# A change to a kernel

A Trainium2 kernel in raw Bass. Each change is traced through the code before it is run; then its result is given, and at the end why.

## The inputs

From the reference program:

~~~python
D_MODEL = 1024
BATCH = 1
SEQ = 1024
DEPTH = 1
MIX_WIDTH = D_MODEL
RWKV_WIDTH = MIX_WIDTH // 2
RWKV_HEAD_DIM = 64
RWKV_HEADS = RWKV_WIDTH // RWKV_HEAD_DIM
RWKV_DECAY_LORA = 64
RWKV_AAA_LORA = 64
RWKV_GATE_LORA = 128
RWKV_GN_EPS = 64e-5
GLA_WIDTH = MIX_WIDTH - RWKV_WIDTH
GLA_HEADS = 4
GLA_DV = GLA_WIDTH // GLA_HEADS
GLA_DK = GLA_DV // 2
GLA_KEY_WIDTH = GLA_HEADS * GLA_DK
GLA_GATE_LORA = 16
GLA_GATE_TEMP = 16.0
GLA_CHUNK = 64
CONV_WIDTH = 3
PLE_DIM = 256
D_FF = -(-8 * D_MODEL // (3 * 256)) * 256
NORM_EPS = 1e-6
RWKV_SPLITS = (RWKV_WIDTH, 2 * RWKV_WIDTH, 3 * RWKV_WIDTH,
               3 * RWKV_WIDTH + 2 * RWKV_DECAY_LORA,
               3 * RWKV_WIDTH + 2 * RWKV_DECAY_LORA + RWKV_AAA_LORA)
RWKV_IN_WIDTH = RWKV_SPLITS[-1] + RWKV_GATE_LORA
GLA_SPLITS = (2 * GLA_KEY_WIDTH + GLA_WIDTH, 2 * GLA_KEY_WIDTH + 2 * GLA_WIDTH)
GLA_IN_WIDTH = GLA_SPLITS[-1] + 2 * GLA_GATE_LORA
IN_WIDTH = RWKV_IN_WIDTH + GLA_IN_WIDTH
GRID_W = 64
def setup_inputs(seed=0):
    out = dict(first_inputs(seed))
    for name, value in second_inputs(seed + 1).items():
        if name != "x":
            out[name + "_2"] = value
    return out
def setup_inputs(seed=0):
    import zlib
    import numpy as np
    out = dict(_drawn_inputs(seed))
    spreads = {}
    factors = {'rwkv_ln_b': 5.857,
     'gla_a_up': 3.0,
     'ple_gate_b': 8.0,
     'ctx_2': 6.264,
     'c_ctx_2': 3.003,
     'b_ada_2': 3.407,
     'norm1_g_2': 8.0,
     'norm2_g_2': 22.074,
     'dw_bias_2': 36.919,
     'conv_ln_g_2': 51.803,
     'conv_ln_b_2': 47.371,
     'rpb_2': 25.1,
     'final_g_2': 21.769}
    for name, (base, spread) in spreads.items():
        noise = np.random.default_rng([zlib.crc32(name.encode()), seed]).standard_normal(out[name].shape)
        drawn = base * np.exp(spread * noise) if base else spread * noise
        out[name] = __import__('jax').numpy.asarray(drawn.astype(out[name].dtype))
    for name, factor in factors.items():
        out[name] = (out[name] * factor).astype(out[name].dtype)
    return out
~~~

## The kernel

This version passes the check below. Parts that the changes do not touch are left out, as marked.

~~~python
import math
from contextlib import ExitStack
import numpy as np
import concourse.bass as bass
from concourse import mybir
F32 = mybir.dt.float32
F32R = mybir.dt.float32r
ALU = mybir.AluOpType
ACTF = mybir.ActivationFunctionType
AX = mybir.AxisListType
PART = 128
TOK = 1024
HALF = 512
D = 1024
DC = D // PART
CH = 64
NBLK = TOK // PART
# ... lines 18 to 25 left out
DFF = 2816
DFF2 = 4096
CTX = 256
HEADS = 8
GRID = 64
# ... lines 31 to 36 stand in the diff
DECAY = -math.exp(-0.5)
def constants():
    c = {}
    f = np.float32
    c["ident"] = np.eye(PART, dtype=f)
    t = np.arange(PART)
    same = (t[:, None] // CH) == (t[None, :] // CH)
# ... lines 44 to 49 left out
        ps, pq = pos[:, None], pos[None, :]
# ... lines 51 to 83 left out
    tok = np.arange(TOK)
    ch = np.arange(64)
    p = np.where((ch < 32)[:, None], (tok // GRID)[None, :], (tok % GRID)[None, :]).astype(f)
# ... lines 87 to 91 left out
    cs = np.clip(np.arange(GRID) - WIN_C // 2, 0, GRID - WIN_C)
    inside = (np.arange(GRID)[None, :] >= cs[:, None]) & (np.arange(GRID)[None, :] < cs[:, None] + WIN_C)
# ... lines 94 to 98 left out
        self.sem, self.step, self.n, self.at = nc.alloc_semaphore(name), step, 0, {}
    def one(self, *name):
        self.n += 1
        if name:
            self.at[name] = self.n
        return self.sem, self.step
# ... lines 105 to 117 left out
    def wait_ge(self, *marks):
        for counter, n in marks:
            if counter.real and n > self.seen.get(counter, 0):
                self.seen[counter] = n
                self.e.wait_ge(counter.sem, n * counter.step)
# ... lines 123 to 130 left out
def blk(n):
    return slice(n * PART, (n + 1) * PART)
def rep(ap, n):
    return ap.unsqueeze(1).to_broadcast([ap.shape[0], n] + list(ap.shape[1:]))
# ... lines 135 to 138 left out
H01 = [slice(0, 64), slice(64, 128)]
class Columns:
    def __init__(self):
        self.rows, self.at, self.n = [], {}, 0
    def add(self, name, ap2d):
        self.at[name] = self.n
# ... lines 145 to 150 left out
class Kernel:
    def __init__(self, nc, ins, out):
# ... lines 153 to 158 left out
        self.sp = self.engine("sp", nc.sync)
        self.engines = (self.pe, self.act, self.dve, self.pool, self.sp)
        self.t_misc, self.t_h, self.t_st, self.t_in = (self.transfer(n) for n in ("t_misc", "t_h", "t_st", "t_in"))
        self.t_n, self.t_z, self.t_keep = (self.transfer(n) for n in ("t_n", "t_z", "t_keep"))
        self.t_k, self.t_r = ([self.transfer(f"{n}{k}") for k in range(8)] for n in ("t_k", "t_r"))
        self.t_b = [self.transfer(f"t_b{k}") for k in range(4)]
        self.t_lat = [self.transfer(f"t_lat{k}") for k in range(2)]
# ... lines 166 to 171 stand in the diff
        self.ps = nc.alloc_psum_tensor("ps", [PART, 8, HALF], F32)
        self.room, self.made, self.also = 0, 0, {}
        self.dram = {}
        for n, shape in (("h", (NBLK, PART, D)), ("rows", (4, D)), ("la", (NBLK, PART, 512)), ("sg", (2, NBLK + 1, PART, RW)), ("lo", (3, PART, TOK)),
                         ("nd", (2, LANES, PART, CH)), ("zd", (2, 8, 4, 2, 2, 16, 16)), ("v", (PART, 4, TOK)), ("y_gla", (PART, 4, TOK)),
                         ("rpb", (HEADS, RPB_R, GRID, PART))):
            self.dram[n] = nc.dram_tensor(f"{n}_dram", shape, F32, kind="Internal").ap()
# ... lines 179 to 182 left out
    def transfer(self, name):
        t = Count(self.nc, name, 16)
        self.counters.append(t)
        return t
    def sb(self, name, shape, dt=F32):
# ... lines 188 to 191 left out
        t = self.nc.alloc_sbuf_tensor_at(f"{name}_{self.made}", shape, dt, offset=self.base + self.room)
# ... lines 193 to 201 left out
        at = self.cols_at[name] + k
# ... lines 203 to 238 left out
        self.columns, self.cols_at, self.nt = c, c.at, -(-c.n // PART)
# ... lines 240 to 246 left out
        self.rows = sb("rows", [PART, self.nt, PART])
# ... lines 248 to 250 left out
    def plan_block1(self):
# ... lines 252 to 301 left out
        self.rp = sb("b_rp", [HEADS * RPB_R, PART])
# ... lines 303 to 307 left out
        put = self.put
# ... lines 309 to 343 left out
    def put(self, kb, name, shape, dt=F32):
        self.room = self.r0 + int(1024 * kb)
        return self.sb(name, shape, dt)
    def plan_tail(self):
        put, wide, rows = self.put, [PART, DC, TOK], [PART, NBLK, D]
        hf, row = [PART, DC, HALF], [PART, D]
        self.o_w, self.o_wh, self.ys = put(32, "o_w", [PART, DC, D]), put(140, "o_wh", [PART, DC, D], F32R), put(172, "ys_h", wide, F32R)
        self.o_wl, self.ys_l = put(32, "o_wl", [PART, DC, D], F32R), put(0, "ys_l", wide, F32R)
        self.H = put(64, "H", rows)
# ... lines 353 to 365 left out
        self.Yc, self.VVe, self.q, self.qr = put(32, "Yc", [PART, 4, TOK]), put(48, "VVe", [PART, NBLK, RW]), put(64, "q", [PART, 4, TOK]), put(80, "qr", [PART, 4, TOK])
        self.hc = [put(80, "hc_h", [PART, DC, CTX], F32R), put(88, "hc_l", [PART, DC, CTX], F32R)]
        self.cw = [[put(at + 4 * k, "cw", row, dt) for k in range(2)] for at, dt in ((96, F32), (112, F32R), (104, F32R))]
        self.kr, self.cp = put(152, "kr", [PART, 4, TOK]), put(168, "cp", [PART, 4, TOK + TAPS - 1])
        self.glu, self.vcT = put(184.5, "glu", [PART, TOK]), put(201, "vcT", [PART, CTX])
        self.vT = [self.glu, put(188.5, "vT", [PART, TOK])]
        self.kc, self.vc, self.crow, self.swap = put(192.5, "kc", [PART, 4, CTX]), put(196.5, "vc", [PART, 2, RW]), put(192.5, "crow", [PART, 2, D]), put(200.5, "swap", [PART, PART])
# ... lines 373 to 378 stand in the diff
        self.PT, self.ob = put(184, "PT", [PART, 12 * PART]), [put(28 + 2 * k, "ob", [PART, 8, CH]) for k in range(2)]
        self.o2_w, self.o2_h, self.y2_h, self.H2 = put(112, "o2_w", [PART, DC, D]), put(0, "o2_h", [PART, DC, D], F32R), put(64, "y2_h", wide, F32R), put(152, "H2", rows)
        self.o2_l, self.Ya_l, self.Yc_l = put(112, "o2_l", [PART, DC, D], F32R), put(96, "Ya_l", [PART, 4, TOK], F32R), put(32, "Yc_l", [PART, 4, TOK], F32R)
        self.g1_row, self.hs_b, self.g7 = put(144, "g1_row", row), put(148, "hs_b", row), put(200, "g7", row)
# ... lines 383 to 472 left out
    def split_load_sp(self, tag, ring, blocks, j, low=None):
        sp, w = self.sp, blocks[j]
        if j >= 2:
            sp.wait_ge((low or self.dve)[tag, "wl", j - 2])
        kc, m = w.shape[0] // PART, w.shape[1]
        sp.e.dma_start(ring[0][j % 2][:, 0:kc * m].rearrange("p (c n) -> p c n", c=kc), w.rearrange("(c p) n -> p c n", p=PART)) \
            .then_inc(*self.t_w[j % 2].one(tag, "w", j))
    def third_load_sp(self, tag, ring, blocks, j):
        sp, w = self.sp, blocks[j]
        if j >= 3:
            sp.wait_ge(self.pe[tag, j - 3])
        kc, m = w.shape[0] // PART, w.shape[1]
# ... lines 485 to 512 left out
    def split_pe(self, tag, ring, blocks, x, evac, order, ready={}, after={}, low=None):
        pe, ps, begun = self.pe, self.ps, set()
        for j, h in order:
            kc, m = blocks[j].shape[0] // PART, blocks[j].shape[1]
# ... lines 517 to 540 left out
    def rsqrt_dve(self, tag, n, sums, op0, c0, op1=None, c1=None, src=None, dst=None):
# ... lines 542 to 544 left out
        dve.c.tensor_scalar(v, self.ps[:, 4, 0:n] if src is None else src, c0, c1, op0, op1 if op1 is not None else ALU.bypass).then_inc(*dve.one(tag, "v"))
# ... lines 546 to 550 left out
        dve.c.tensor_tensor(y if dst is None else dst, y, t, ALU.mult).then_inc(*dve.one(tag, "y"))
# ... lines 552 to 571 left out
    def setup_sp(self):
        sp = self.sp
        sp.e.dma_start(self.ident[:], self.i["k_ident"]).then_inc(*self.t_misc.one("ident"))
        sp.wait_ge(self.dve["zeroed"])
        for at, k, src in self.columns.rows:
            sp.e.dma_start(self.rows[at % PART:at % PART + k, at // PART, 0:src.shape[1]], src).then_inc(*self.t_misc.one("rows"))
# ... lines 578 to 616 left out
        dve, at = self.dve, self.cols_at["norm_mix_pre"]
# ... lines 618 to 632 left out
    def gla_in_sp(self):
        sp, i, blocks = self.sp, self.i, self.gla_blocks()
# ... lines 635 to 648 left out
        sp.e.dma_start(self.rp[:, 48:48 + RPB_C], i["rpb_2"].rearrange("a h r c -> (a h r) c")).then_inc(*self.t_st.one("rp"))
        for j in range(5, 7):
            self.split_load_sp("g", self.w, blocks, j)
        sp.wait_ge(self.t_st["rp"])
        sp.e.dma_start(self.dram["rpb"].rearrange("h r q c -> (h r) q c"), rep(self.rp[:], GRID)).then_inc(*self.t_h.one("rpb"))
# ... lines 654 to 656 left out
        sp.e.dma_start(self.dram["la"].rearrange("n p c -> p n c"), self.g_la[:]).then_inc(*self.t_misc.one("la"))
# ... lines 658 to 666 left out
        after = {(j, 1): (lambda t=j - 2: decays(t)) for j in range(2, 6)}
        after[0, 1] = lambda: self.over_pe("x", NBLK, self.x_w[0][:].rearrange("p a b -> p (a b)"))
# ... lines 669 to 674 left out
    def gla_in_act(self):
        act, at, blocks = self.act, self.cols_at, self.gla_blocks()
# ... lines 677 to 685 left out
        act.e.activation(two(self.g_inv[:]), self.ps[:, 6:8, :], ACTF.Copy).then_inc(*act.one("x_inv"))
        act.wait_ge(act["cc"])
        hs = (slice(0, NBLK // 2), slice(NBLK // 2, NBLK))
        for j in range(13):
# ... lines 690 to 698 left out
            if j == 4:
                act.c.activation(self.g_qkv[:, 0:2, :], self.g_qkv[:, 0:2, :], ACTF.Copy, scale=CH ** -0.5).then_inc(*act.one())
            if j == 7:
# ... lines 702 to 704 left out
                for n, h in enumerate(hs):
                    act.c.activation(self.g_lb[:, h], self.g_lb[:, h], ACTF.Ln, bias=1.0).then_inc(*act.one("ln", n))
# ... lines 707 to 762 left out
        sp, i, la = self.sp, self.i, self.dram["la"]
# ... lines 764 to 779 left out
        at = self.gla_chunk(u)[d] * CH
# ... lines 781 to 785 left out
    def gla_sums_pe(self, g, pr):
        pe, t = self.pe, g // 2
        pe.wait_ge(self.pool["lal", t])
        for d in range(2):
# ... lines 790 to 795 left out
            pe.e.matmul(self.ps[:, d, :], self.g_lal[t % 2][rows, d, blk(pr)], self.gsum[rows, d, :], start=False, stop=True) \
                .then_inc(*pe.one("g_sum", g, pr, d))
    def gla_scan_pe(self):
        pe, act, dve, ps = self.pe, self.act, self.dve, self.ps
# ... lines 800 to 838 left out
        pe, ps, Kb, Qs = self.pe, self.ps, self.g_Kb[n % 2], self.g_Qs[n % 2]
# ... lines 840 to 862 left out
    def gla_scan_act(self):
        pe, act, dve, ps = self.pe, self.act, self.dve, self.ps
# ... lines 865 to 868 left out
        for b in range(4):
            act.wait_ge(pe["g_VT", b])
            act.e.activation(self.g_VT[:, 2 * b:2 * b + 2].rearrange("p c l v -> p (c l v)"), ps[:, b, :], ACTF.Copy).then_inc(*act.one("g_VT", b))
        act.wait_ge(pe["g_VT", NBLK - 1])
        def exps(g, pr):
            for d in range(2):
                act.wait_ge(pe["g_sum", g, pr, d])
# ... lines 876 to 878 left out
                act.e.activation(self.g_E[g % 2][:, 2 * d + pr].rearrange("p a b -> p (a b)"), ps[:, d, :], ACTF.Exp).then_inc(*act.one("g_E", g, pr, d))
        def keys(n, d):
            act.wait_ge(pe["g_sc", n, d])
            act.e.activation(self.g_KeT[n % 2][:, L[d]], ps[:, 2 + 2 * d:4 + 2 * d, 448:512], ACTF.Copy).then_inc(*act.one("g_KeT", n, d))
        for u in range(-2, NSUB):
# ... lines 884 to 896 left out
            if 0 <= u < NBLK:
                act.wait_ge(pe["g_oo", u])
                for d in range(2):
                    act.e.activation(self.gla_out_of(u, d), self.gla_made(d), ACTF.Copy).then_inc(*act.one("g_o", u))
# ... lines 901 to 909 left out
    def gla_scan_dve(self):
        pe, act, dve, ps = self.pe, self.act, self.dve, self.ps
# ... lines 912 to 917 left out
        def scores(n, d):
# ... lines 919 to 921 left out
            dve.c.tensor_tensor(SM[:], ps[:, 2 + 2 * d:4 + 2 * d, 0:GLEV * CH + 1], rep(self.gmask[:, d], 2), ALU.mult).then_inc(*dve.one("g_sm", n, d))
# ... lines 923 to 996 left out
    def rwkv_in_sp(self):
        sp, i, blocks, sg = self.sp, self.i, self.rwkv_blocks(), self.dram["sg"]
# ... lines 999 to 1001 left out
        sp.e.dma_start(self.dram["y_gla"], self.g_o[:]).then_inc(*self.t_keep.one("y_gla"))
        for dst, src in ((self.r_hsel[:], i["k_head_sel"]), (self.r_aup[:], i["rwkv_a_up"][0]), (self.eye[:], i["k_stack_eye"])):
            sp.e.dma_start(dst, src).then_inc(*self.t_misc.one())
# ... lines 1005 to 1013 left out
        for j in range(15):
# ... lines 1015 to 1017 left out
            if j == 4:
                sp.wait_ge(self.act["r_sglo"])
                sp.e.dma_start(self.dram["lo"][2], self.r_sglo[:]).then_inc(*self.t_st.one("lo"))
            store(self.RJOBS.get((j, 1)))
            if 8 <= j < 12:
                x = j - 8
                sp.wait_ge(self.dve["r_sh", 7 + x])
                sp.e.dma_start(self.dram["v"][:, x, :], self.rkv[:, x, :]).then_inc(*self.t_k[x].one("v", x))
# ... lines 1026 to 1038 left out
        pe, act, dve, ps = self.pe, self.act, self.dve, self.ps
# ... lines 1040 to 1067 left out
        blocks, after = self.rwkv_blocks(), {}
# ... lines 1069 to 1084 left out
        for r, src in enumerate((self.gain[:, 0, :], self.mod[:, 16:24, 0], self.gain[:, 2, :], self.mod[:, 40:48, 0])):
# ... lines 1086 to 1088 left out
    def rwkv_job_act(self, kind, n):
# ... lines 1090 to 1093 left out
        elif kind == "av":
            act.wait_ge(pe["av", n])
            if n == 2:
                act.wait_ge(self.t_st["lo"], dve["k", 0])
            elif n == 3:
                act.wait_ge(dve["r_read", 14], dve["r_sh", 13])
            act.e.activation(two(self.bb[:, n, :]), self.ps[:, 6:8, :], ACTF.Sigmoid, bias=self.col("rwkv_a0", n)).then_inc(*act.one("av", n))
# ... lines 1101 to 1105 left out
        elif kind == "VT":
# ... lines 1107 to 1109 left out
            act.e.activation(self.VT[:, :, n, :], self.ps[:, 6:8, :].rearrange("p b (t c) -> p (b t) c", c=CH), ACTF.Copy).then_inc(*act.one("VT", n))
    def rwkv_in_act(self):
        act, dve, blocks = self.act, self.dve, self.rwkv_blocks()
        act.wait_ge(self.pe["xr", "over"])
        act.e.activation(two(self.r_inv[:]), self.ps[:, 6:8, :], ACTF.Copy).then_inc(*act.one("xr_inv"))
# ... lines 1115 to 1170 left out
    def rwkv_in_dve(self):
# ... lines 1172 to 1179 left out
        for j in range(15):
            dst, mu, rows = self.rwkv_dst(j)
# ... lines 1182 to 1230 left out
    def rwkv_scan_sp(self):
        sp, sg, pe, dve = self.sp, self.dram["sg"], self.pe, self.dve
# ... lines 1233 to 1253 left out
        sp.wait_ge(dve["pr", NSUB - 1])
        for dst, src in ((self.r_hones[:], i["k_head_ones"]), (self.r_hsel2[:], i["k_head_sel"]), (self.r_gup[:], i["rwkv_g_up"][0]),
                         (self.r_sglo2[:], self.dram["lo"][2])):
            sp.e.dma_start(dst, src).then_inc(*self.t_misc.one("ro"))
        sp.e.dma_start(self.r_v[:], self.dram["v"]).then_inc(*self.t_keep.one("v_back"))
        self.meet(sp, "rwkv_scan", self.t_misc["ro"], self.t_keep["v_back"])
    def hb(self, d, b, at=0):
# ... lines 1261 to 1278 left out
    def right_sides_pe(self, u):
        pe, act, dve = self.pe, self.act, self.dve
        tok = [w[0] // CH for w in self.gla_where(u // 2, u % 2)]
# ... lines 1282 to 1290 left out
    def rwkv_scan_pe(self):
        pe, act, dve, ps = self.pe, self.act, self.dve, self.ps
        for u in range(-2, NSUB):
            n, m = u + 2, u + 1
            sums = u % 2 == 0 and (u + 4) // 2 < NBLK
            if u >= 0:
                tok = [w[0] // CH for w in self.gla_where(u // 2, u % 2)]
                S, XT, AR, BKT, MM, NM = self.S[u % 2], self.XT[u % 2], self.AR[u % 3], self.BKT[u % 3], self.MM[u % 3], self.NM[u % 3]
                v = lambda l, H: self.VT[H, tok[l // 4], l % 4, :]
            if n < NSUB:
                AR_n = self.AR[n % 3]
                for w, name in ((0, "gb"), (1, "gk")):
                    for d in range(2):
                        pe.wait_ge(dve["pr", n])
# ... lines 1305 to 1371 left out
    def exps_act(self, t):
        act, pe, dve, ps = self.act, self.pe, self.dve, self.ps
        L = [slice(0, 4), slice(4, 8)]
        for d in range(2):
# ... lines 1376 to 1378 left out
            if t:
                act.wait_ge(dve["pr", 2 * t - 1])
# ... lines 1381 to 1383 left out
    def rwkv_scan_act(self):
        pe, act, dve, ps = self.pe, self.act, self.dve, self.ps
        L = [slice(0, 4), slice(4, 8)]
        for u in range(-2, NSUB):
            if u >= 0:
                for d in range(2):
                    act.wait_ge(pe["rh", u, d])
                    act.e.activation(self.Rn[:, L[d]], self.hb(d, 2), ACTF.Copy, scale=-1.0).then_inc(*act.one("Rn", u, d))
                for d in range(2):
                    act.wait_ge(pe["uu", u, d])
                    act.e.activation(self.U[:, L[d]], self.hb(d, 2, 256), ACTF.Copy).then_inc(*act.one("U", u, d))
            if 0 <= u < NSUB // 2:
                for d in range(2):
                    tok = self.gla_where(u // 2, u % 2)[d][0]
                    act.wait_ge(pe["yy", u, d])
                    act.e.activation(self.B[:, 0:4, tok:tok + CH], self.hb(d, 2), ACTF.Copy).then_inc(*act.one("y", u, d))
# ... lines 1400 to 1416 left out
                pool.e.tensor_copy(self.Z16[:, :, 1], self.eye16[:]).then_inc(*pool.one("one", n))
# ... lines 1418 to 1420 left out
    def substitute_dve(self, n, first, end):
# ... lines 1422 to 1426 left out
        def both(x, second, first, rest):
            return bass.AP(tensor=x.tensor, offset=x.offset + first, ap=[x.ap[0], [second - first, 2]] + rest)
# ... lines 1429 to 1439 left out
    def rwkv_scan_dve(self):
        pe, act, dve, ps = self.pe, self.act, self.dve, self.ps
# ... lines 1442 to 1447 left out
        def both(x, y):
            return bass.AP(tensor=x.tensor, offset=x.offset, ap=[x.ap[0], [y.offset - x.offset, 2]] + list(x.ap[1:]))
        def products(n):
            t, AR, BK, F = n // 2, self.AR[n % 3], self.BK, self.F[n % 3]
            (tok, s), (tok_b, s_b) = self.gla_where(t, n % 2)
            W, W_b = slice(tok, tok + CH), slice(tok_b, tok_b + CH)
# ... lines 1454 to 1469 left out
            dve.c.tensor_copy(lanes(self.last[:]), end).then_inc(*dve.one("pr", n))
        products(0)
        for u in range(-2, NSUB):
# ... lines 1473 to 1478 left out
            if n < NSUB:
                for w, to, name in ((0, self.NM[n % 3], "nm"), (1, self.MM[n % 3], "mm")):
                    for d in range(2):
                        dve.wait_ge(pe[("gb", "gk")[w], n, d])
                        dve.e.tensor_tensor(to[:, L[d]].rearrange("p l a b -> p l (a b)"), self.fb(d, w),
                                            rep(self.gram_mask[:, d].rearrange("p a b -> p (a b)"), 4), ALU.mult).then_inc(*dve.one(name, n, d))
# ... lines 1485 to 1488 left out
            if u >= NSUB // 2:
                for d in range(2):
                    tok = self.gla_where(u // 2, u % 2)[d][0]
                    yv = self.B[:, 0:4, tok:tok + CH]
# ... lines 1493 to 1499 left out
            if 0 <= m < NSUB:
                for d in range(2):
                    dve.wait_ge(pe["p4", m, d])
                    dve.e.tensor_tensor(self.T[:, L[d]], self.hb(d, 0), rep(self.lev_mask[:, 0, d], 4), ALU.mult).then_inc(*dve.one("t4", m, d))
            if 0 <= m < NSUB:
# ... lines 1505 to 1508 left out
                for d in range(2):
                    dve.wait_ge(pe["p5", m, d])
                    dve.e.tensor_tensor(self.T[:, L[d]], self.hb(d, 0), rep(self.lev_mask[:, 1, d], 4), ALU.mult).then_inc(*dve.one("t5", m, d))
# ... lines 1512 to 1520 left out
    def rwkv_out_sp(self):
        sp = self.sp
        sp.e.dma_start(self.B[:, 4:8, :], self.dram["y_gla"]).then_inc(*self.t_in.one("y_gla_back"))
        self.chunks_sp("o", self.o_w, "w_out")
        sp.wait_ge(self.pe["ro_sums", 3])
        self.row_sp(self.n_post, self.i["norm_mix_post"], self.t_b[0], "n_post")
        sp.wait_ge(self.pe["ro_bonus", 3])
# ... lines 1528 to 1536 stand in the diff
        self.part_act(high[:, k, :], x[:, k, :], tag, "wh", k)
    def low_in_place(self, eng, low, x, high, *name):
        eng.e.tensor_tensor(low, x, high.bitcast(F32), ALU.subtract).then_inc(*eng.one(*name))
    def head_sum_pe(self, src, base, *name):
        pe = self.pe
        for h in range(2):
            mm = pe.e.matmul(self.ps[:, base + h, :], self.r_hones[:], src[:, half(h)], start=True, stop=True)
# ... lines 1544 to 1547 left out
    def rwkv_out_pe(self):
# ... lines 1549 to 1551 left out
        def sums(c):
            pe.wait_ge(act["ro_sq", c])
            self.token_sums_pe(self.r_sq[c % 2][:], self.r_hsel2[:], 16 * c, NBLK, "ro_sums", c, bank=6)
# ... lines 1555 to 1596 left out
    def rwkv_out_act(self):
# ... lines 1598 to 1606 left out
        def wide(c):
# ... lines 1608 to 1610 left out
            act.e.activation(self.r_wide[c % 2][:].rearrange("p (b h w) -> p b h w", b=NBLK, h=2),
                             self.st[:, 1, 16 * c:16 * c + 16].rearrange("p (b h) -> p b h", h=2).unsqueeze(3).to_broadcast([PART, NBLK, 2, CH]),
                             ACTF.Copy).then_inc(*act.one("ro_wide", c))
# ... lines 1614 to 1655 left out
        pe, act, dve, ps = self.pe, self.act, self.dve, self.ps
# ... lines 1657 to 1711 left out
    def row_sp(self, dst, src, counter, name):
        self.sp.e.dma_start(dst[:], src.to_broadcast([PART, D])).then_inc(*counter.one(name))
    def square_act(self, tag, t, col, x, junk):
        act, c = self.act, slice(col + t, col + t + 1)
        act.e.activation(junk, x, ACTF.Square, accum_out=self.st[:, 0, c]).then_inc(*act.one(tag, "sq", t))
        act.wait_ge(act[tag, "sq", t])
        act.e.activation(self.st[:, 1, c], self.st[:, 0, c], ACTF.Sqrt, scale=1.0 / D, bias=self.eps[:]).then_inc(*act.one(tag, "sqrt", t))
# ... lines 1719 to 1754 left out
        sp, i = self.sp, self.i
# ... lines 1756 to 1821 left out
    def mlp_sp(self, tag, f, nblk, ups, down, first, rows=lambda: None):
        sp, pe = self.sp, self.pe
# ... lines 1824 to 1843 left out
    def part_act(self, high, x, *name):
        self.act.e.activation(high, x, ACTF.Copy).then_inc(*self.act.one(*name))
# ... lines 1846 to 1848 left out
        pe, act, dve, ps = self.pe, self.act, self.dve, self.ps
# ... lines 1850 to 1908 left out
    def up_high_act(self, tag, f, g, free=()):
        act = self.act
        act.wait_ge(self.t_w[g % 2][tag, "up", g], *free)
# ... lines 1912 to 1944 left out
    def mlp_dve(self, tag, f, nblk, finish, hidden, add, early, tail=lambda t: None):
# ... lines 1946 to 2003 left out
    def ple_sp(self):
        sp, i, pe = self.sp, self.i, self.pe
# ... lines 2006 to 2015 left out
        for t in range(NBLK):
# ... lines 2017 to 2021 left out
            sp.e.dma_start(self.dram["h"][t], self.H[:, t, :]).then_inc(*self.t_h.one("h3", t))
# ... lines 2023 to 2070 left out
    def ple_act(self):
# ... lines 2072 to 2084 left out
        for t in range(NBLK):
            act.wait_ge(pe["pp", t])
            act.e.activation(two(self.e[:, t, :]), self.bank2(t), ACTF.Copy).then_inc(*act.one("e", t))
# ... lines 2088 to 2169 left out
    def ada_act(self, q):
        act, g, k = self.act, q // DC, q % DC
        act.wait_ge(self.t_a[q % 4]["aw", q])
        for who in self.ada_whos(q):
# ... lines 2174 to 2178 left out
            act.e.activation(to[:], self.aw[q % 4][:], ACTF.Copy, scale=self.cc[:, k, who:who + 1]).then_inc(*act.one("ada", q, who))
# ... lines 2180 to 2206 left out
    def ada_gain_dve(self):
        dve, at = self.dve, self.cols_at
        for k, (g, sc, who) in enumerate((("norm1_g_2", 8, 0), ("norm1_g_2", 8, 1), ("norm2_g_2", 32, 0))):
            dve.c.scalar_tensor_tensor(out=self.gain[:, k, :], in0=self.mod[:, sc:sc + DC, who], scalar=1.0, in1=self.cols[:, at[g]:at[g] + DC],
                                       op0=ALU.add, op1=ALU.mult).then_inc(*dve.one("gain", k))
    def in2_blocks(self):
# ... lines 2213 to 2218 stand in the diff
        sp.e.dma_start(self.crow[:], i["ctx_2"].rearrange("a (n p) c -> p (a n) c", p=PART)).then_inc(*self.t_in.one("ctx"))
        sp.e.dma_start(self.swap[:], i["k_swap"]).then_inc(*self.t_misc.one("swap"))
        for j in range(2, 20):
            self.split_load_sp("u", self.cw, blocks, j, self.pool if j == 2 else self.dve)
            if j == 15:
                sp.wait_ge(pe["VV", 3])
                sp.e.dma_start(self.rope[0][:], i["k_rope_cos"]).then_inc(*self.t_misc.one())
                sp.e.dma_start(self.rope[1][:], i["k_rope_sin"]).then_inc(*self.t_misc.one("rope"))
        sp.wait_ge(dve["ln_sum"])
# ... lines 2228 to 2241 stand in the diff
        pe.wait_ge(self.dve["c", "hs", 1], self.dve["hx", NBLK - 1])
        for c in range(DC):
            for n in range(2):
                tr = pe.e.transpose(self.ps[:, 4 + c // 2, (c % 2) * CTX + n * PART:(c % 2) * CTX + (n + 1) * PART], self.crow[:, n, blk(c)], self.ident[:])
        tr.then_inc(*pe.one("c_t"))
    def context_product_pe(self, j):
# ... lines 2248 to 2252 left out
        for k in range(DC):
            for m, (a, b) in enumerate(((wh, 0), (wh, 1), (wl, 0))):
                mm = pe.e.matmul(self.ps[:, 4, 0:CTX], a[:, k, :], self.hc[b][:, k, :], start=(k == 0 and m == 0), stop=(k == DC - 1 and m == 2))
# ... lines 2256 to 2266 left out
    def swap_pe(self, c, src, base, *ready):
        pe = self.pe
        pe.wait_ge(self.t_misc["swap"], *ready)
        for h in range(2):
            mm = pe.e.matmul(self.ps[:, base + h, :], self.swap[:], src[:, half(h)], start=True, stop=True)
        mm.then_inc(*pe.one("rope", c))
    def norm_mean_pe(self):
        pe = self.pe
        pe.wait_ge(self.dve["ln_sum"], self.act["kvc", 15], self.act["VV", 3])
        for h in range(2):
            mm = pe.e.matmul(self.ps[:, 4 + h, :], self.ones[:], self.qr[:, 0, half(h)], start=True, stop=True)
        mm.then_inc(*pe.one("ln_mean"))
    def norm_sums_pe(self):
        pe = self.pe
        pe.wait_ge(self.dve["ln_sq", 3])
        for t in range(NBLK):
            mm = pe.e.matmul(self.ps[:, 4, 2 * t:2 * t + 2], self.qr[:, 1, blk(t)], self.ones[:, 0:2], start=True, stop=True)
        mm.then_inc(*pe.one("ln", "sums"))
    def norm_over_pe(self):
        pe = self.pe
        pe.wait_ge(self.dve["ln", "wide"])
        for t in range(NBLK):
            tr = pe.e.transpose(self.ps[:, 4 + t // 4, (t % 4) * PART:(t % 4 + 1) * PART], self.qr[:, 2, blk(t)], self.ident[:])
        tr.then_inc(*pe.one("ln", "over"))
    def mixers2_pe(self):
        pe, ps, act, dve = self.pe, self.ps, self.act, self.dve
# ... lines 2293 to 2295 left out
        after = {(j, 0): (lambda j=j: self.context_product_pe(j)) for j in range(8, 16)}
        after[0, 0] = lambda: self.hx_turn_pe(NBLK - 2)
        after[1, 0] = lambda: self.hx_turn_pe(NBLK - 1)
        after[1, 1] = self.context_pe
        for n in range(4):
            after[9 + n, 1] = lambda n=n: self.values_turn_pe(n)
        after[13, 1] = lambda: self.swap_pe(4, self.kr[:, 0, :], 6, act["u", 12], act["VV", 3])
        after[15, 1] = lambda: self.swap_pe(5, self.kr[:, 1, :], 6, act["u", 13], dve["rope", 4])
# ... lines 2304 to 2308 left out
        both(16, (self.norm_mean_pe,), (self.swap_pe, 6, self.kr[:, 2, :], 6, act["u", 14], dve["rope", 5]))
        both(17, (self.norm_sums_pe,), (self.swap_pe, 7, self.kr[:, 3, :], 6, act["u", 15], dve["rope", 6]))
# ... lines 2311 to 2317 left out
    def mixers2_act(self):
# ... lines 2319 to 2326 left out
        for j in range(20):
# ... lines 2328 to 2338 left out
            elif j < 12:
# ... lines 2340 to 2342 left out
                act.e.activation(two(self.vT[n % 2][:]), self.bank2(j), ACTF.Copy).then_inc(*act.one("u", j))
                if n:
                    act.wait_ge(pe["VV", n - 1])
                act.e.activation(self.vcT[:], self.ps[:, 4, 0:CTX], ACTF.Copy).then_inc(*act.one("kvc", j))
                act.at["vT", n] = act.n
                self.values_out_act(n - 1)
            else:
                dst = self.q[:, j - 16, :] if j >= 16 else self.kr[:, j - 12, :]
                act.e.activation(two(dst), self.bank2(j), ACTF.Copy, scale=self.SC if j >= 16 else 1.0).then_inc(*act.one("u", j))
                if j < 16:
                    act.e.activation(self.kc[:, j - 12, :], self.ps[:, 4, 0:CTX], ACTF.Copy).then_inc(*act.one("kvc", j))
# ... lines 2354 to 2376 left out
    def values_out_act(self, n):
# ... lines 2378 to 2381 left out
        act.e.activation(self.VVe[:, :, blk(n)], self.turned(6), ACTF.Copy).then_inc(*act.one())
        act.e.activation(self.vc[:, :, blk(n)], self.ps[:, 5, 0:CTX].rearrange("p (a c) -> p a c", a=2), ACTF.Copy).then_inc(*act.one("VV", n))
    def mixers2_dve(self):
        act, pe, dve, ps = self.act, self.pe, self.dve, self.ps
# ... lines 2386 to 2395 left out
        def context():
            dve.wait_ge(pe["c_t"])
            turned = ps[:, 4:8, :].rearrange("p b (c t) -> p (b c) t", c=2)
            dve.c.tensor_tensor(turned, turned, rep_last(self.gain[:, 1, :].unsqueeze(2), CTX), ALU.mult).then_inc(*dve.one())
            dve.c.tensor_tensor(turned, turned, rep_last(self.mod[:, 0:DC, 1:2], CTX), ALU.add).then_inc(*dve.one("c_m"))
            dve.wait_ge(act["c_h"])
            self.part_dve(self.hc[1][:].rearrange("p (b c) t -> p b (c t)", b=4), ps[:, 4:8, :], self.hc[0][:].rearrange("p (b c) t -> p b (c t)", b=4), "c_l")
# ... lines 2403 to 2411 left out
        def rope(c, base):
            src, dst = (self.q[:, c, :], self.qr[:, c, :]) if c < 4 else (self.kr[:, c - 4, :], self.kr[:, c - 4, :])
            dve.wait_ge(pe["rope", c], self.t_misc["rope"])
            dve.e.tensor_tensor(ps[:, base:base + 2, :], ps[:, base:base + 2, :], two(self.rope[1][:]), ALU.mult).then_inc(*dve.one())
            dve.e.tensor_tensor(dst, src, self.rope[0][:], ALU.mult).then_inc(*dve.one())
            dve.c.tensor_tensor(two(dst), two(dst), ps[:, base:base + 2, :], ALU.add).then_inc(*dve.one("rope", c))
        mean, inv, tmp = self.qr[:, 0, :], self.qr[:, 1, :], self.qr[:, 2:4, :]
# ... lines 2419 to 2433 left out
        def norm_inverse():
            self.rsqrt_dve("ln", 2 * NBLK, [pe["ln", "sums"]], ALU.mult, 1.0 / RW, ALU.add, 1e-6, src=ps[:, 4, 0:2 * NBLK])
# ... lines 2436 to 2442 left out
        for s in range(20):
# ... lines 2444 to 2450 left out
            if s == 1:
                context()
# ... lines 2453 to 2472 left out
    K8 = WIN_R * GRID
    PAIRS = NBLK * 4
    @staticmethod
    def windows(t):
        out = []
        for r in (2 * t, 2 * t + 1):
            rs = min(max(r - WIN_R // 2, 0), ROWS - WIN_R)
            out.append((rs, WIN_R - 1 + rs - r))
# ... lines 2481 to 2506 stand in the diff
                pe.wait_ge(act["PT", g - 1, n])
            for j in range(6 * n, 6 * n + 6):
                if g and j == 4:
                    pe.wait_ge(dve["PT", g - 1])
                tr = pe.e.transpose(ps[:, 4 + j // 4, (j % 4) * PART:(j % 4 + 1) * PART], self.P[g % 2][n][:, blk(j % 6)], self.ident[:])
            tr.then_inc(*pe.one("PT", g, n))
        def values(g, n):
            t, pr = divmod(g, 4)
            rs, at = self.windows(t)[n][0], (2 * pr + n) * CH
# ... lines 2516 to 2530 stand in the diff
        for g in range(self.PAIRS):
            t, pr = divmod(g, 4)
            turn_probs(g, 0)
            turn_probs(g, 1)
            if g + 2 < self.PAIRS:
                scores(g + 2)
            if g == 0:
                pe.wait_ge(self.t_in["VV"])
            if pr == 0 and t:
# ... lines 2540 to 2546 stand in the diff
        def exps(g, n):
            u, (nctx, high, s_win, s_ctx) = 2 * (g % 4) + n, self.a_st[g // 4 % 2]
            act.wait_ge(dve["sc", g, n])
            if g >= 2:
                act.wait_ge(pe["PT", g - 2, n])
            if g >= 8:
                act.wait_ge(dve["ob", g // 4 - 2])
            P = self.P[g % 2][n]
            act.e.activation(P[:, 0:self.K8], self.sc[g % 2][n][:], ACTF.Exp, scale=-1.0, bias=high[:, u:u + 1], accum_out=s_win[:, u:u + 1]).then_inc(*act.one())
            act.e.activation(P[:, self.K8:], ps[:, 2 + g % 2, n * CTX:(n + 1) * CTX], ACTF.Exp, bias=high[:, u:u + 1], accum_out=s_ctx[:, u:u + 1]) \
                .then_inc(*act.one("exp", g, n))
        def turned(g, n):
            act.wait_ge(pe["PT", g, n])
            if g:
                act.wait_ge(pe["val", g - 1, n])
            act.e.activation(self.PT[:, 2 * n * HALF:(2 * n + 1) * HALF], ps[:, 4 + 2 * n, :], ACTF.Copy).then_inc(*act.one("PT", g, n))
        def folded(t):
# ... lines 2564 to 2570 stand in the diff
            turned(g, 0)
            turned(g, 1)
            if g % 4 == 0 and g:
                folded(g // 4 - 1)
            if g + 1 < self.PAIRS:
# ... lines 2576 to 2579 left out
    def attention_dve(self):
        pe, act, dve, ps = self.pe, self.act, self.dve, self.ps
        dve.wait_ge(self.t_misc["a_const"])
        def softmax(g):
            t, pr = divmod(g, 4)
# ... lines 2585 to 2599 stand in the diff
            if g:
                dve.wait_ge(pe["val", g - 1, 1])
            dve.e.tensor_copy(self.PT[:, HALF:2 * HALF], ps[:, 5, :]).then_inc(*dve.one("PT", g))
        def normalise(t):
            nctx, high, s_win, s_ctx = self.a_st[t % 2]
# ... lines 2605 to 2608 left out
            if t >= 2:
                dve.wait_ge(pe["fold", t - 2])
            dve.c.tensor_tensor(self.ob[t % 2][:], ps[:, 7, :].rearrange("p (u c) -> p u c", u=8), rep_last(s_win.unsqueeze(2), CH), ALU.mult) \
                .then_inc(*dve.one("ob", t))
        softmax(0)
        softmax(1)
        for g in range(self.PAIRS):
# ... lines 2616 to 2618 left out
            if g + 2 < self.PAIRS:
# ... lines 2620 to 2622 left out
    def mix2_sp(self):
        sp, i = self.sp, self.i
        self.row_sp(self.g1_row, self.dram["rows"][1:2, :], self.t_b[0], "g1_row")
        self.row_sp(self.g7, self.dram["rows"][2:3, :], self.t_b[1], "g7")
        for t in range(NBLK):
            sp.e.dma_start(self.H2[:, t, :], self.dram["h"][t]).then_inc(*self.t_r[t].one("h3", t))
    def mix2_pe(self):
        pe, act, dve, pool = self.pe, self.act, self.dve, self.pool
        for t in range(NBLK):
# ... lines 2632 to 2634 left out
            self.rows_pe("o2", t, (lambda k: self.y2_h[:, k, blk(t)], lambda k: (self.Ya_l, self.Yc_l)[k // 4][:, k % 4, blk(t)]),
                         (lambda k: self.o2_h[:, k, :], lambda k: self.o2_l[:, k, :]), lambda k: [pool["o2", "wl", k] if k % 2 else dve["o2", "wl", k]],
# ... lines 2637 to 2652 left out
    def hx2_low_dve(self, t):
        dve, bank = self.dve, self.hn_bank(t)
        dve.wait_ge(self.pe["n7", "tr", t])
        self.shift_dve(bank, 24, "n7", "sh", t)
        dve.wait_ge(self.act["n7", "h", t])
        self.part_dve(self.hx2[t // 4][1][:, :, blk(t % 4)], self.turned(bank), self.hx2[t // 4][0][:, :, blk(t % 4)], "n7", "l", t)
    def y2_high_act(self, t):
        act = self.act
        act.e.activation(self.y2_h[:, 0:4, blk(t)], self.Ya[:, :, blk(t)], ACTF.Copy).then_inc(*act.one())
        act.e.activation(self.y2_h[:, 4:8, blk(t)], self.Yc[:, :, blk(t)], ACTF.Copy).then_inc(*act.one("y2_h", t))
    def y2_low_dve(self, t):
        dve = self.dve
        dve.wait_ge(self.act["y2_h", t])
        self.low_in_place(dve, self.Ya_l[:, :, blk(t)], self.Ya[:, :, blk(t)], self.y2_h[:, 0:4, blk(t)])
        self.low_in_place(dve, self.Yc_l[:, :, blk(t)], self.Yc[:, :, blk(t)], self.y2_h[:, 4:8, blk(t)], "y2_l", t)
    def mix2_act(self):
# ... lines 2669 to 2671 left out
        for k in range(DC):
            self.chunk_high_act("o2", self.o2_h, self.o2_w, k)
        self.y2_high_act(1)
        for t in range(NBLK):
# ... lines 2676 to 2679 left out
            if t == NBLK - 1:
                self.up_high_act("m", self.f2, 0, [self.pe["o2", t]])
            act.wait_ge(self.dve["n7", "h", t])
            self.square_act("n7", t, 40, two(self.H2[:, t, :]), junk)
    def mix2_pool(self):
        pool = self.pool
        for k in range(1, DC, 2):
            pool.wait_ge(self.act["o2", "wh", k])
            self.low_in_place(pool, self.o2_l[:, k, :], self.o2_w[:, k, :], self.o2_h[:, k, :], "o2", "wl", k)
    def mix2_dve(self):
        dve, pe = self.dve, self.pe
        self.y2_low_dve(0)
        for k in range(0, DC, 2):
            dve.wait_ge(self.act["o2", "wh", k])
            self.low_in_place(dve, self.o2_l[:, k, :], self.o2_w[:, k, :], self.o2_h[:, k, :], "o2", "wl", k)
        self.y2_low_dve(1)
        dve.wait_ge(self.t_b[0]["g1_row"], self.t_b[1]["g7"])
        for t in range(NBLK):
# ... lines 2698 to 2701 left out
            dve.wait_ge(pe["o2", t])
# ... lines 2703 to 2712 left out
    def hx2_second_dve(self):
        dve = self.dve
        dve.wait_ge(self.pe["o2", NBLK - 1])
# ... lines 2716 to 2772 left out
        sp, out = self.sp, self.out.rearrange("b (n p) c -> n p (b c)", p=PART)
# ... lines 2774 to 2795 left out
~~~

## The check

Each version is built for the chip and then run in the instruction-level simulator with its race detector on. The run must end, and the outputs must be finite and agree with the reference within bounds. A version can fail by a data race, a semaphore race, a deadlock, NaN or inf, wrong values, a read of memory that it has not written, or a refusal by the build. The simulator fills memory that was never written with NaN and refuses most reads of bytes that still belong to an earlier tile.

## Change 1, to the kernel above

~~~diff
--- before.py
+++ after.py
@@ -31,6 +31,7 @@
 ROWS = TOK // GRID
 WIN_R, WIN_C = 8, 16
 RPB_R, RPB_C = 2 * WIN_R - 1, 2 * WIN_C - 1
+RPB_X = 14
 TAPS = 31
 HEAD_START = 24
 NEG = -1.0e30
@@ -166,6 +167,7 @@
         self.t_zb, self.t_nb = self.transfer("t_zb"), self.transfer("t_nb")
         self.t_x = [self.transfer(f"t_x{k}") for k in range(3)]
         self.t_a = [self.transfer(f"t_a{k}") for k in range(4)]
+        self.t_bx = [self.transfer(f"t_bx{n}") for n in range(4)]
         self.t_w = [self.transfer(f"t_w{n}") for n in range(2)]
         self.t_d = [self.transfer(f"t_d{n}") for n in range(2)]
         self.t_out = [self.transfer(f"t_out{n}") for n in range(2)]
@@ -373,6 +375,7 @@
         self.rope = put(184.5, "cos", [PART, TOK]), put(188.5, "sin", [PART, TOK])
         self.VVo, self.bias, self.Ya = put(14, "VVo", [PART, NBLK - 1, RW]), put(168, "bias", [PART, 4, RPB_R, GRID]), put(96, "Ya", [PART, 4, TOK])
         self.cmask, self.aeye = put(183, "cmask", [PART, GRID]), put(183.25, "aeye", [PART, CH])
+        self.bias_x = [put(at, "bias_x", [PART, RPB_X, GRID]) for at in (133.5, 137, 140.5, 200.5)]
         a_st = put(183.5, "a_st", [PART, 2, 4, 8])
         self.a_st = [[a_st[:, x, k, :] for k in range(4)] for x in range(2)]
         self.P, self.sc = ([[put(at + w * (2 * x + n), name, [PART, 256 * w]) for n in range(2)] for x in range(2)] for name, at, w in (("P", 0, 3), ("sc", 144, 2)))
@@ -1528,9 +1531,9 @@
         for t in range(NBLK):
             sp.e.dma_start(self.H[:, t, :], self.i["x"].rearrange("b (n p) c -> n p (b c)", p=PART)[t]).then_inc(*self.t_r[t].one("x", t))
         self.meet(sp, "rwkv_out", self.t_in["y_gla_back"])
-    def chunks_sp(self, tag, dst, name, *free):
+    def chunks_sp(self, tag, dst, name, *free, ks=range(8)):
         self.sp.wait_ge(*free)
-        for k in range(DC):
+        for k in ks:
             self.sp.e.dma_start(dst[:, k, :], self.i[name][0][blk(k), :]).then_inc(*self.t_k[k].one(tag, k))
     def chunk_high_act(self, tag, high, x, k):
         self.act.wait_ge(self.t_k[k][tag, k])
@@ -2213,6 +2216,11 @@
         w = self.i["w_in_2"][0]
         glu = [w[:, at + PART * g:at + PART * (g + 1)] for g in range(4) for at in (2048, 1536)]
         return glu + [w[:, PART * n:PART * (n + 1)] for n in (8, 9, 10, 11, 4, 5, 6, 7, 0, 1, 2, 3)]
+    def rpb_rows(self, h, rows):
+        return bass.AP(tensor=self.dram["rpb"].tensor, offset=h * RPB_R * GRID * PART + GRID - 1, ap=[[PART - 1, GRID], [GRID * PART, rows], [1, GRID]])
+    def bias_x_sp(self, pr):
+        for h in range(2):
+            self.sp.e.dma_start(self.bias_x[pr][H01[1 - h]], self.rpb_rows(2 * pr + h, RPB_X)).then_inc(*self.t_bx[pr].one("bias_x", pr))
     def mixers2_sp(self):
         sp, i, pe, act, dve = self.sp, self.i, self.pe, self.act, self.dve
         blocks = self.in2_blocks()
@@ -2228,14 +2236,13 @@
         sp.e.dma_start(self.cmask[:], i["k_col_mask"]).then_inc(*self.t_misc.one())
         sp.e.dma_start(self.aeye[:], i["k_stack_eye"]).then_inc(*self.t_misc.one("a_const"))
         for h in range(HEADS):
-            src = bass.AP(tensor=self.dram["rpb"].tensor, offset=h * RPB_R * GRID * PART + GRID - 1,
-                          ap=[[PART - 1, GRID], [GRID * PART, RPB_R], [1, GRID]])
-            H = (h % 2) * 64
-            sp.e.dma_start(self.bias[H:H + 64, h // 2, :, :], src).then_inc(*self.t_st.one("bias"))
+            sp.e.dma_start(self.bias[H01[h % 2], h // 2, :, :], self.rpb_rows(h, RPB_R)).then_inc(*self.t_st.one("bias"))
         sp.wait_ge(pe["u", 19])
+        for pr in range(3):
+            self.bias_x_sp(pr)
         sp.e.dma_start(self.VVo[0:64], self.VVe[64:128, 0:NBLK - 1, :]).then_inc(*self.t_in.one())
         sp.e.dma_start(self.VVo[64:128], self.VVe[0:64, 1:NBLK, :]).then_inc(*self.t_in.one("VV"))
-        self.chunks_sp("o2", self.o2_w, "w_out_2")
+        self.chunks_sp("o2", self.o2_w, "w_out_2", ks=range(0, 5))
         self.meet(sp, "mixers2", self.t_st["bias"])
     def context_pe(self):
         pe = self.pe
@@ -2481,26 +2488,39 @@
         return out
     def attention_sp(self):
         sp = self.sp
+        self.bias_x_sp(3)
+        sp.wait_ge(self.dve["sc", self.PAIRS - 1, 1])
+        self.chunks_sp("o2", self.o2_w, "w_out_2", ks=range(5, 8))
         self.meet(sp, "attention")
     def attention_pe(self):
         pe, act, dve, ps = self.pe, self.act, self.dve, self.ps
         def scores(g):
             t, pr = divmod(g, 4)
-            for n in range(2):
-                tok, key = (2 * t + n) * GRID, self.windows(t)[n][0] * GRID
-                if g:
-                    pe.wait_ge(dve["sc", g - 1, n])
-                for H in H01:
-                    pe.e.matmul(ps[H, n, :], self.qr[H, pr, tok:tok + GRID], self.kr[H, pr, key:key + self.K8], start=True, stop=True)
-                if n == 0 and pr == 2 and t:
-                    fold(t - 1)
+            if pr == 2 and t:
+                pe.wait_ge(dve["ob", t - 1])
+                fold(t - 1, 0, 7)
+            if g:
+                pe.wait_ge(dve["sc", g - 1, 0], dve["sc", g - 1, 1])
             if g >= 2:
                 pe.wait_ge(act["exp", g - 2, 1])
-            for n in range(2):
+            def window(n):
+                tok, key = (2 * t + n) * GRID, self.windows(t)[n][0] * GRID
+                for h, H in enumerate(H01):
+                    mm = pe.e.matmul(ps[H01[h ^ n], n, :], self.qr[H, pr, tok:tok + GRID], self.kr[H, pr, key:key + self.K8], start=True, stop=True)
+                return mm
+            def context(n):
                 tok = (2 * t + n) * GRID
-                for H in H01:
-                    mm = pe.e.matmul(ps[H, 2 + g % 2, n * CTX:(n + 1) * CTX], self.q[H, pr, tok:tok + GRID], self.kc[H, pr, :], start=True, stop=True)
-            mm.then_inc(*pe.one("sc", g))
+                for h, H in enumerate(H01):
+                    mm = pe.e.matmul(ps[H01[h ^ n], 2 + g % 2, n * CTX:(n + 1) * CTX], self.q[H, pr, tok:tok + GRID], self.kc[H, pr, :], start=True, stop=True)
+                return mm
+            window(0)
+            context(1).then_inc(*pe.one("c1", g))
+            window(1)
+            pe.wait_ge(pe["c1", g])
+            context(0).then_inc(*pe.one("sc", g))
+            if pr == 2 and t:
+                pe.wait_ge(pe["fold_0", t - 1])
+                fold(t - 1, 1, 7)
         def turn_probs(g, n):
             pe.wait_ge(act["exp", g, n])
             if g:
@@ -2516,15 +2536,15 @@
             pe.wait_ge(act["PT", g, n], dve["PT", g])
             for j in range(6):
                 v = (self.VVo, self.VVe)[rs % 2 == 0][:, rs // 2 + j, blk(pr)] if j < 4 else self.vc[:, j - 4, blk(pr)]
-                for H in H01:
-                    mm = pe.e.matmul(ps[H, 7, at:at + CH], self.PT[:, blk(6 * n + j)][:, H], v[:, H], start=(j == 0), stop=(j == 5))
+                for h, H in enumerate(H01):
+                    mm = pe.e.matmul(ps[H, 7, at:at + CH], self.PT[:, blk(6 * n + j)][:, H], v[:, H01[h ^ n]], start=(j == 0), stop=(j == 5))
             mm.then_inc(*pe.one("val", g, n))
-        def fold(t):
-            pe.wait_ge(dve["ob", t])
-            for u in range(8):
-                for H in H01:
-                    mm = pe.e.matmul(ps[H, 7, u * GRID:(u + 1) * GRID], self.ob[t % 2][H, u, :], self.aeye[H], start=True, stop=True)
-            mm.then_inc(*pe.one("fold", t))
+        def fold(t, n, bank):
+            for pr in range(4):
+                u = 2 * pr + n
+                for h, H in enumerate(H01):
+                    mm = pe.e.matmul(ps[H01[h ^ n], bank, u * GRID:(u + 1) * GRID], self.ob[t % 2][H, u, :], self.aeye[H], start=True, stop=True)
+            mm.then_inc(*pe.one(("fold_0", "fold")[n], t))
         pe.wait_ge(self.t_misc["a_const"])
         scores(0)
         scores(1)
@@ -2540,7 +2560,9 @@
                 pe.wait_ge(act["Y", t - 1])
             values(g, 0)
             values(g, 1)
-        fold(NBLK - 1)
+        pe.wait_ge(dve["ob", NBLK - 1])
+        fold(NBLK - 1, 0, 7)
+        fold(NBLK - 1, 1, 6)
         self.meet(pe, "attention")
     def attention_act(self):
         pe, act, dve, ps = self.pe, self.act, self.dve, self.ps
@@ -2564,7 +2586,8 @@
             act.wait_ge(pe["fold", t])
             for n in range(2):
                 tok = (2 * t + n) * GRID
-                act.e.activation(self.Ya[:, :, tok:tok + GRID], ps[:, 7, :].rearrange("p (u n c) -> p n u c", u=4, n=2)[:, n], ACTF.Copy).then_inc(*act.one("Y", t))
+                bank = 6 if t == NBLK - 1 and n else 7
+                act.e.activation(self.Ya[:, :, tok:tok + GRID], ps[:, bank, :].rearrange("p (u n c) -> p n u c", u=4, n=2)[:, n], ACTF.Copy).then_inc(*act.one("Y", t))
         exps(0, 0)
         exps(0, 1)
         for g in range(self.PAIRS):
@@ -2585,15 +2608,18 @@
             nctx, high, s_win, s_ctx = self.a_st[t % 2]
             if t == 0:
                 dve.e.tensor_tensor(self.bias[:, pr], self.bias[:, pr], rep(self.cmask[:], RPB_R), ALU.add).then_inc(*dve.one("bias"))
+                dve.wait_ge(self.t_bx[pr]["bias_x", pr])
+                dve.e.tensor_tensor(self.bias_x[pr][:], self.bias_x[pr][:], rep(self.cmask[:], RPB_X), ALU.add).then_inc(*dve.one("bias"))
             dve.wait_ge(pe["sc", g])
             dve.e.tensor_reduce(nctx[:, 2 * pr:2 * pr + 2], ps[:, 2 + g % 2, :].rearrange("p (n c) -> p n c", n=2), AX.X, ALU.max, negate=True) \
                 .then_inc(*dve.one("ctx", g))
             dve.c
             for n in range(2):
                 u, off = 2 * pr + n, self.windows(t)[n][1]
+                bias = self.bias_x[pr] if n else self.bias[:, pr]
                 if g >= 2:
                     dve.wait_ge(act["exp", g - 2, n])
-                dve.e.tensor_tensor_reduce(out=self.sc[g % 2][n][:], in0=ps[:, n, :], in1=self.bias[:, pr, off:off + WIN_R, :].rearrange("p r c -> p (r c)"),
+                dve.e.tensor_tensor_reduce(out=self.sc[g % 2][n][:], in0=ps[:, n, :], in1=bias[:, off:off + WIN_R, :].rearrange("p r c -> p (r c)"),
                                            scale=-1.0, scalar=nctx[:, u:u + 1], op0=ALU.add, op1=ALU.min, accum_out=high[:, u:u + 1]).then_inc(*dve.one("sc", g, n))
         def turned(g):
             dve.wait_ge(pe["PT", g, 1])
~~~

### Trace

1. Hunks in order.
   - `RPB_X = 14` is a constant.
   - `t_bx` adds four DMA counters.
   - `bias_x` is four [128,14,64] fp32 tiles at 133.5, 137, 140.5 and 200.5 KiB.
   - `chunks_sp` takes `ks`.
   - `rpb_rows` and `bias_x_sp` are new.
   - `mixers2_sp` loads `bias_x` 0..2 and only chunks 0..4 of `o2_w`.
   - `attention_sp` loads `bias_x[3]`, then chunks 5..7.
   - `scores` swaps partition halves for n=1 and reorders; adds `c1`.
   - `values` takes `v[:, H01[h ^ n]]`.
   - `fold` is split by n and takes a bank; adds `fold_0`.
   - The last fold uses banks 7 and 6, and `folded` reads them.
   - `softmax` masks and reads `bias_x` for n=1.

2. Do the new tiles overlap live data? 14*64*4 = 3584 bytes = 3.5 KiB each, so the ranges are 133.5–137, 137–140.5, 140.5–144 and 200.5–204. `sc` starts at 144. `vc` is 196.5–200.5. `bias` is 168–183, then `cmask`, `aeye` and `a_st` end at 183.75, and `PT` is 184–190. The top, 204, is where `g7` (200, 4 KiB) already ends. The only overlap during attention is `o2_w`, 112–144. Its chunk k is at 112+4k, so chunks 0..4 end at 132, and chunk 5 (132–136) is the first to touch `bias_x[0]`. The split at 5 is exact.

3. Is 133.5–144 free when it is loaded? Both the old `chunks_sp` and the new loads follow `sp.wait_ge(pe["u", 19])` on SP, and the old load wrote all of 112–144 with no further wait. The new bytes are a subset. `bias_x[3]` covers `swap` (200.5–201) and `vcT` (201–202), whose readers are PE instructions of mixers2. It is issued after `self.meet(sp, "mixers2", ...)`. The body of `meet` is left out; the `g7` load at 200 in `mix2_sp` comes behind such a phase end in the same way. Nothing printed contradicts a barrier.

4. Can chunks 5..7 overwrite `bias_x` still being read? SP waits on `dve["sc", 63, 1]`. The last read of tiles 0..2 is in g=62, which is earlier on the DVE queue, a strict FIFO, and the same counter includes its increments. `chunk_high_act` still waits on `t_k[k][tag, k]` for each chunk, so the consumer is covered whichever list loaded it.

5. Are 14 rows enough? For n=1, r is odd and off = 7 + rs − r. At r=1, rs=0, off=6, rows 6..13. At r=7, rs=3, off=3. At r=15, rs=8, off=0. The largest end is 14, exactly `RPB_X`. For n=0 at r=0, off=7 and end 15, and that one uses the full `bias`.

6. Are the `bias_x` loads complete before use? Two DMAs on `t_bx[pr]` make the mark 2, a wait for 32, which is both full increments; no later DMA shares the counter, so early engine completions cannot satisfy it. The Trainium skill's DMA page says only the full count means that all data landed, and that is what is waited for. The mask add on DVE follows that wait. It is followed by the `tensor_reduce`, then the bare `dve.c` before the `tensor_tensor_reduce`. The add into `bias` relied on the same line; its definition is left out, but its use is to order DVE behind itself. `rep(self.cmask[:], RPB_X)` gives [128,14,64], matching the tile.

7. Do the halves agree? `bias_x_sp` puts head h in half 1−h. `window(1)` writes head h to `ps[H01[h ^ 1], 1, :]`, and `context(1)` does likewise. Maxima, sums and P are per partition, so they follow. After the transpose, columns H01[h] of PT hold head h^n, and `values` takes `v[:, H01[h ^ n]]`, the same head, with output in half h. `fold` reads `ob[H, u]`, head h^n, and writes `ps[H01[h ^ n]]`, half = head. Ya keeps its layout.

8. Row tiles on PE now differ within a bank. The PSUM page warns that two TensorE writes from different row tiles into one bank × quadrant collide. Bank 2+g%2 gets row half 0 → column half 1 from `context(1)`, then row half 0 → column half 0 from `context(0)`: quadrants 0–1 see rows 64..127, then rows 0..63. Between them stands `pe.wait_ge(pe["c1", g])`, whose increment sits on the last matmul of `context(1)`; matmuls complete in order, so both are done. The two matmuls inside one context use different quadrants. Bank 0 always has the straight mapping, bank 1 always the crossed one. At g+2, bank 2+g%2 is reused only after `act["exp", g, 1]`, which follows `sc` of g.

9. Bank 7: `fold(t-1, 0, 7)` is straight, then `pe.wait_ge(pe["fold_0", t - 1])`, then crossed `fold(t-1, 1, 7)`. Before them, `dve["ob", t - 1]` means that the values were read out. After them, `values(4t, 0)` waits on `act["Y", t - 1]`, and ACT waits on `fold`, which increments last. At the end, n=1 goes to bank 6: the transposes there were read by `turned(63, 1)`, and `values(63, 1)` waited on `act["PT", 63, 1]`. `folded` picks bank 6 only for t=15, n=1, with columns u*64, u=2pr+1 as written.

10. Do `start=True` flags harm an open group? Scores and folds are single matmuls, so clearing bits leaves their finished data. The `values` groups run only after Y, outside any fold. No partial sum is open when a fold clears bank 7.

11. Deadlock? At t=1, `scores(6)` runs in PE iteration g=4: it waits on `ob` 0, then `sc` 5, then `exp` (4,1). `ob` 0 needs `val` (3,1), issued in iteration 3. The old code also needed `ob` before `sc` of the same g, so the unseen DVE loop position is asked for nothing stronger. `exp` (4,1) comes from ACT iteration 3, before `folded(0)` in iteration 4, so the later `fold` mark makes no cycle. SP's wait on `sc` 63 blocks nothing that attention needs, since `bias_x[3]` is issued ahead of it.

12. Operands: off-diagonal tiles such as row 0, column 64 start at multiples of 32, which the TensorE page allows; each tile is 64×64. The `rpb` source pattern is the old one with fewer rows, read behind the `bias` loads on the same SP queue; the wait for its write lies in unprinted lines, and the new loads come after them.

13. Forecast: no fault follows from the printed lines. The riskiest new access is the second row tile writing bank 2+g%2, closed by `pe.wait_ge(pe["c1", g])`; next is `bias_x[3]` over `swap`, which rests on `meet`. The version should pass.

Verdict before the run: it passes the check (chance of passing: 84 in 100).

### Result

The version passed the check. It also gave the right result on a Trainium2 chip.

## Why change 1 passed

A near version failed with a data race:

~~~text
PsumBankConflict: PSUM bank conflict (core 0): PE WRITE(ps) and the earlier PE WRITE(ps) both use PSUM bank 2, partitions 0-31, and nothing orders them: the earlier instruction is PE instruction #13333 and engine PE is only synchronized with PE instructions through #13329. PSUM collision: two Tensor Engine matmuls from different row tiles (stationary operands at SBUF partitions 64 and 0, tiling mode 64x64) write the same PSUM bank quadrant (partitions 0-63 and 0-63) without ordering. The PE array runs different row tiles of one tiling mode concurrently; on trn2 this is NRT error 1004 (PSUM_COLLISION) at 4 or more fp32 columns per matmul and silently wrong sums at 1-2 columns.
[cut]
~~~

From that version to this one:

~~~diff
--- before.py
+++ after.py
@@ -2515,8 +2515,10 @@
                 return mm
             window(0)
-            context(1)
+            context(1).then_inc(*pe.one("c1", g))
             window(1)
+            pe.wait_ge(pe["c1", g])
             context(0).then_inc(*pe.one("sc", g))
             if pr == 2 and t:
+                pe.wait_ge(pe["fold_0", t - 1])
                 fold(t - 1, 1, 7)
         def turn_probs(g, n):
@@ -2543,6 +2545,5 @@
                 for h, H in enumerate(H01):
                     mm = pe.e.matmul(ps[H01[h ^ n], bank, u * GRID:(u + 1) * GRID], self.ob[t % 2][H, u, :], self.aeye[H], start=True, stop=True)
-            if n:
-                mm.then_inc(*pe.one("fold", t))
+            mm.then_inc(*pe.one(("fold_0", "fold")[n], t))
         pe.wait_ge(self.t_misc["a_const"])
         scores(0)
~~~

The break was easiest in the two context products. They now write one bank, `2 + g % 2`, from crossed row tiles. For h=1, `context(1)` sends stationary rows 64–127 to output partitions 0–63. For h=0, `context(0)` sends rows 0–63 to those same partitions.

The deciding rule is on the PSUM page and in the message: different row tiles of one tiling mode may not write one bank and quadrant at the same time, and program order on the Tensor engine does not prevent it. The lines that hold are `context(1).then_inc(*pe.one("c1", g))` and `pe.wait_ge(pe["c1", g])`. The mark sits on the last matmul of `context(1)`, and matmuls complete in order, so both are finished.

The near version had a bare `context(1)` and no wait. Its message names bank 2, partitions 0-31, and stationary operands at partitions 64 and 0. The pair is likely the h=1 matmul of `context(1)` against the h=0 matmul of `context(0)` at an even g.

The fold pair in bank 7 has the same shape and the same remedy, a completion wait on PE between `fold(t - 1, 0, 7)` and `fold(t - 1, 1, 7)`: here `pe.wait_ge(pe["c1", g])` already gives it, since `fold_0` is an earlier mark on the same counter, and `pe.wait_ge(pe["fold_0", t - 1])` adds no further wait. No run shows that one failing alone (not run). The old code wrote each half straight, `ps[H, ...]` from `self.q[H, ...]`, so no quadrant there changed row tile. No chip run of the near version is shown.

The trace in hindsight. The forecast was right. Step 8 decided it: it found two row tiles meeting in bank 2+g%2 and closed that with the `c1` wait, which is exactly what the near version lacked. Step 9 did the same for bank 7 with `fold_0`, a mark that the `c1` wait already covers.

Three steps carry wrong indices. `NBLK` is `TOK // PART` = 8 and `PAIRS` is `NBLK * 4` = 32, so the last pair is g=31 and the last t is 7. Step 4's 62 and 63 should be 30 and 31, step 9's 63 and t=15 should be 31 and t=7, and step 11's `sc` 63 should be `sc` 31. The arguments hold with these values, since the code uses `self.PAIRS - 1` and `NBLK - 1`. Other numbers recounted: each tile is 14*64*4 = 3584 bytes, chunk 5 covers 132–136 KiB, the largest n=1 row end is 14, and the `t_bx` mark of 2 is a wait for 32.

Steps 3, 6, 11 and 12 rested partly on left-out lines: the body of `meet`, the `dve.c` property, the placing of loop calls and the wait on the `rpb` write. The pass settles these for the simulator. The chip run gave the right result too.

To carry over. When a change crosses partition halves so that different row tiles of one tiling mode write one PSUM bank and quadrant, check that a completion wait on the Tensor engine itself, or an explicit drain of it, stands between the two writes, even when their columns differ.
